# Forgetting-attention layer followed by an RWKV-7 layer with adaptive modulation

A Trainium2 kernel in Tile, and a series of changes to it. Each change is traced through the code, then its result is given.

The first layer streams weight tiles from DRAM, splits them into float32r high and low parts and projects with three matmuls per 128-row weight slice into 512-column PSUM banks; it then does gated softmax attention head pair by head pair. The second layer runs one main loop over 74 projection tiles of 16 steps each, and every step calls `fl.tick()`, which runs generator tasks from a heap in order of their start times. Those tasks build low-rank gates, keys and 32-by-32 inverses, then `stage` prepares each head pair and `chain` runs its eight-chunk recurrence. `InOrder` with `pe.on` set keeps TensorE instructions in the order in which the code issues them. Intermediate tensors pass through DRAM tiles such as `rTd`, `qtd` and `ypd`, so a consumer is ordered behind its producer only when the producer's store is issued first.

## The inputs

The reference program's inputs, by name, type and shape:

~~~text
x: float32 [1, 512, 2048]
c: float32 [1, 2048]
norm_w: float32 [2, 2048]
w_mod: float32 [2, 2048, 6144]
b_mod: float32 [2, 6144]
fox_w_in: float32 [1, 2048, 8224]
fox_b_f: float32 [1, 32]
fox_q_norm_w: float32 [1, 64]
fox_k_norm_w: float32 [1, 64]
fox_w_out: float32 [1, 2048, 2048]
rwkv_mu: float32 [1, 6, 2048]
rwkv_w_in: float32 [1, 4, 2048, 2048]
rwkv_w0: float32 [1, 2048]
rwkv_w1: float32 [1, 2048, 96]
rwkv_w2: float32 [1, 96, 2048]
rwkv_a0: float32 [1, 2048]
rwkv_a1: float32 [1, 2048, 96]
rwkv_a2: float32 [1, 96, 2048]
rwkv_v0: float32 [1, 2048]
rwkv_v1: float32 [1, 2048, 64]
rwkv_v2: float32 [1, 64, 2048]
rwkv_k_k: float32 [1, 2048]
rwkv_k_a: float32 [1, 2048]
rwkv_r_k: float32 [1, 32, 64]
rwkv_lnx_w: float32 [1, 2048]
rwkv_lnx_b: float32 [1, 2048]
rwkv_w_out: float32 [1, 2048, 2048]
~~~

## The kernel

This version passes the check below.

~~~python
from contextlib import ExitStack
from heapq import heappop, heappush
import numpy as np
import concourse.bass as bass
import concourse.tile as tile
from concourse import mybir
from concourse.masks import make_identity
F = mybir.dt.float32
R = mybir.dt.float32r
AF = mybir.ActivationFunctionType
OP = mybir.AluOpType
AX = mybir.AxisListType
PSUM = bass.MemoryType.PSUM
DRAM = bass.MemoryType.DRAM
P = 128
T = 512
D = 2048
KT = D // P
H = 32
DH = 64
C = 64
NCH = T // C
LW, LA_, LV = 96, 96, 64
NS0 = 32 + 6 * P
NS1 = 6 * P
NL = LW + LA_ + LV
EDEC = float(np.exp(-0.5))
LN2 = float(np.log(2.0))
V_NW, V_BM, V_MU = 0, 2, 8
V_W0, V_A0, V_V0, V_KK, V_KA, V_RK, V_LW, V_LB = 14, 15, 16, 17, 18, 19, 20, 21
NV = 22
def wtiles(w):
    n = w.shape[1] // P
    return np.ascontiguousarray(w.reshape(KT, P, n, P).transpose(2, 1, 0, 3))
def lay(x, c, norm_w, w_mod, b_mod, fox_w_in, fox_b_f, fox_q_norm_w, fox_k_norm_w,
        fox_w_out, rwkv_mu, rwkv_w_in, rwkv_w0, rwkv_w1, rwkv_w2, rwkv_a0, rwkv_a1,
        rwkv_a2, rwkv_v0, rwkv_v1, rwkv_v2, rwkv_k_k, rwkv_k_a, rwkv_r_k, rwkv_lnx_w,
        rwkv_lnx_b, rwkv_w_out):
    ac = np.ascontiguousarray
    o = {}
    o["xT"] = ac(x[0].T).reshape(KT, P, T)
    o["c"] = ac(c)
    o["wmodT"] = ac(w_mod.transpose(0, 2, 1)).reshape(2, 48, P, D)
    wi = fox_w_in[0]
    fw = wtiles(wi[:, :4 * D])
    o["wq"], o["wk"], o["wv"], o["wz"] = (fw[i * KT:(i + 1) * KT] for i in range(4))
    st = [wi[:, 4 * D:]]
    for j in range(2):
        for i in range(3):
            st.append(wi[:, i * D + j * P:i * D + (j + 1) * P])
    o["wst0"] = ac(np.concatenate(st, 1).reshape(KT, P, NS0))
    o["wo0"] = wtiles(fox_w_out[0])
    o["wst1"] = ac(rwkv_w_in[0, 1][:, :NS1].reshape(KT, P, NS1))
    o["lora"] = ac(np.concatenate([rwkv_w1[0], rwkv_a1[0], rwkv_v1[0]], 1).reshape(KT, P, NL))
    o["wr"], o["wk1"], o["wv1"], o["wz1"] = (wtiles(rwkv_w_in[0, i]) for i in range(4))
    o["wo1"] = wtiles(rwkv_w_out[0])
    o["w2"], o["a2"], o["v2"] = rwkv_w2[0], rwkv_a2[0], rwkv_v2[0]
    rows = [norm_w, b_mod.reshape(6, D), rwkv_mu[0], rwkv_w0, rwkv_a0, rwkv_v0, rwkv_k_k,
            rwkv_k_a, rwkv_r_k.reshape(1, D), rwkv_lnx_w, rwkv_lnx_b]
    o["vecs"] = ac(np.concatenate(rows, 0).reshape(NV, KT, P).transpose(2, 0, 1))
    o["qkw"] = ac(np.stack([np.tile(fox_q_norm_w[0], 2), np.tile(fox_k_norm_w[0], 2)], 1))
    o["bf"] = ac(fox_b_f.T)
    return {k: ac(v, dtype=np.float32) for k, v in o.items()}
class InOrder:
    def __init__(self, tc, engine):
        self.tc, self.engine, self.on, self.last = tc, engine, False, None
    def __getattr__(self, name):
        f = getattr(self.engine, name)
        def issue(*a, **k):
            with ExitStack() as s:
                if self.on and self.last is not None:
                    s.enter_context(self.tc.issue_after(self.last.ins))
                self.last = f(*a, **k)
            return self.last
        return issue
class Flow:
    def __init__(self):
        self.u, self.n, self.heap = 0, 0, []
    def start(self, at, task):
        self.n += 1
        heappush(self.heap, (at, self.n, task))
    def tick(self):
        while self.heap and self.heap[0][0] <= self.u:
            at, _, task = heappop(self.heap)
            d = next(task, None)
            if d is not None:
                self.start(at + d, task)
        self.u += 1
    def drain(self):
        while self.heap:
            self.tick()
def body(ctx, tc, a, out, dbg=None, stop=0):
    nc = tc.nc
    act, dve, pool, sp = nc.scalar, nc.vector, nc.gpsimd, nc.sync
    pe = InOrder(tc, nc.tensor)
    dbg = dbg or {}
    cp = ctx.enter_context(tc.tile_pool(name="cp", bufs=1))
    wp = ctx.enter_context(tc.tile_pool(name="wp", bufs=3))
    cur = {}
    ast = ExitStack()
    ctx.callback(ast.close)
    def act_pool(name, bufs):
        ast.close()
        cur["a"] = ast.enter_context(tc.tile_pool(name=name, bufs=bufs, side="right",
                                                   reuse_waits="tile"))
    pst = ExitStack()
    ctx.callback(pst.close)
    def psum(name, **tags):
        pst.close()
        cur["p"] = pst.enter_context(tc.tile_pool(name=name, bufs=1, space=PSUM,
                                                  reuse_waits="tile"))
        cur["t"] = tags
        assert sum(tags.values()) <= 8
    dr = ctx.enter_context(tc.tile_pool(name="dr", bufs=1, space=DRAM))
    def bank(tag, bufs=None):
        return cur["p"].tile([P, T], F, tag=tag, bufs=cur["t"][tag], name=tag)
    vecs = cp.tile([P, NV, KT], F, name="vecs")
    sp.dma_start(vecs, a["vecs"])
    qkw = cp.tile([P, 2], F, name="qkw")
    sp.dma_start(qkw, a["qkw"])
    bf = cp.tile([32, 1], F, name="bf")
    sp.dma_start(bf, a["bf"])
    ident = cp.tile([P, P], F, name="ident")
    make_identity(nc, ident)
    blk = cp.tile([P, P], F, name="blk")
    pool.memset(blk, 0.0)
    pool.memset(blk[0:64, 0:64], 1.0 / DH)
    pool.memset(blk[64:128, 64:128], 1.0 / DH)
    onesD = cp.tile([P, P], F, name="onesD")
    pool.memset(onesD, 1.0 / D)
    eps = cp.tile([P, 1], F, name="eps")
    pool.memset(eps, 1e-6)
    one = cp.tile([P, 1], F, name="one")
    pool.memset(one, 1.0)
    qwn = cp.tile([P, 1], F, name="qwn")
    pool.tensor_scalar(qwn, qkw[:, 0:1], DH ** -0.5, None, op0=OP.mult)
    bsc = cp.tile([P, 2, KT], F, name="bsc")
    for l in range(2):
        pool.tensor_scalar(bsc[:, l, :], vecs[:, V_BM + 3 * l + 1, :], 1.0, None, op0=OP.add)
    omu = cp.tile([P, 6, KT], F, name="omu")
    pool.tensor_scalar(omu, vecs[:, V_MU:V_MU + 6, :], -1.0, 1.0, op0=OP.mult, op1=OP.add)
    mraw = cp.tile([P, 6, KT], F, name="mraw")
    shift = cp.tile([P, 2, KT], F, name="shift")
    scale = cp.tile([P, 2, KT], F, name="scale")
    gate = cp.tile([P, 2, KT], F, name="gate")
    lneps = cp.tile([P, 1], F, name="lneps")
    pool.memset(lneps, 64e-5)
    lnb = cp.tile([P, 1], F, name="lnb")
    pool.memset(lnb, 10.0 * LN2)
    rmask = cp.tile([P, NCH, C], F, name="rmask")
    pool.memset(rmask, 1.0)
    pool.memset(rmask[:, :, 0:1], 0.0)
    center = cp.tile([P, P], F, name="center")
    pool.tensor_tensor(out=center, in0=ident, in1=blk, op=OP.subtract)
    mk = cp.tile([P, 2, C], F, name="mk")
    pool.memset(mk, 1.0)
    for h in range(2):
        for i in range(2):
            m = mk[64 * h:64 * h + 64, i, :]
            pool.affine_select(out=m, in_=m, pattern=[[1, C]], compare_op=OP.is_ge, fill=0.0,
                               base=i - 1, channel_multiplier=-1)
    vfT = dr.tile([KT, P, T], F, name="vfT")
    x1d = dr.tile([KT, P, T], F, name="x1d")
    qrow = dr.tile([2, H, T], F, name="qrow")
    krow = dr.tile([2, H, T], F, name="krow")
    h1d = dr.tile([KT, P, T + 1], F, name="h1d")
    eId = dr.tile([KT, P, NCH * (C + 1)], F, name="eId")
    atd = dr.tile([KT, P, NCH, C], F, name="atd")
    bkd = dr.tile([KT, P, 2, NCH, C], F, name="bkd")
    qtd = dr.tile([KT, P, NCH, C], F, name="qtd")
    mld = dr.tile([4, P, 32, 32], F, name="mld")
    qld = dr.tile([4, P, 32, 32], F, name="qld")
    kTd = dr.tile([KT, P, T], F, name="kTd")
    ipd = dr.tile([KT, P, T], F, name="ipd")
    aad = dr.tile([KT, P, T], F, name="aad")
    svd = dr.tile([KT, P, T], F, name="svd")
    rTd = dr.tile([KT, P, T], F, name="rTd")
    vvd = dr.tile([KT, P, T], F, name="vvd")
    vtd = dr.tile([KT, T, P], F, name="vtd")
    ypd = dr.tile([KT, P, T], F, name="ypd")
    gd = dr.tile([KT, P, T], F, name="gd")
    def act_hi(hi, src):
        act.activation(hi, src, AF.Copy)
    def split(hi, lo, src):
        act_hi(hi, src)
        dve.tensor_tensor(out=lo, in0=src, in1=hi, op=OP.subtract)
    def new_act(k):
        hi = cur["a"].tile([P, T], R, tag="hi", name="hi")
        lo = cur["a"].tile([P, T], R, tag="lo", name="lo")
        return hi, lo
    def wload(src, nk, m, tag="", pool_=None, bufs=None):
        q = pool_ or wp
        raw = q.tile([P, nk, m], F, tag="raw" + tag, name="raw", bufs=bufs or (2 if q is wp else None))
        sp.dma_start(raw, src)
        hi = q.tile([P, nk, m], R, tag="whi" + tag, name="whi", bufs=bufs)
        lo = q.tile([P, nk, m], R, tag="wlo" + tag, name="wlo", bufs=bufs)
        split(hi, lo, raw)
        return hi, lo
    def mm3(o, w, k, x, first, last, m0=0, m1=P):
        wh, wl = w
        xh, xl = x
        pe.matmul(o, wh[:, k, m0:m1], xh, start=first, stop=False)
        pe.matmul(o, wl[:, k, m0:m1], xh, start=False, stop=False)
        pe.matmul(o, wh[:, k, m0:m1], xl, start=False, stop=last)
    def proj(src, A):
        o = bank("pj")
        for h in range(2):
            w = wload(src[:, 8 * h:8 * h + 8, :], 8, P)
            for k in range(8):
                mm3(o, w, k, A[8 * h + k], h == 0 and k == 0, h == 1 and k == 7)
        return o
    def mod_unit(mp, cb, l, part, t):
        w = mp.tile([P, D], F, tag="wm", name="wm")
        sp.dma_start(w, a["wmodT"][l, part * KT + t])
        i = part
        acc = mraw[:, 3 * l + i, t:t + 1]
        dve.tensor_tensor_reduce(out=w, in0=w, in1=cb, scale=1.0, scalar=0.0, op0=OP.mult,
                                 op1=OP.add, accum_out=acc)
        if part == 0:
            pool.tensor_scalar(shift[:, l, t:t + 1], acc, vecs[:, V_BM + 3 * l, t:t + 1], None,
                               op0=OP.add)
        elif part == 1:
            pool.tensor_scalar(scale[:, l, t:t + 1], acc, bsc[:, l, t:t + 1],
                               vecs[:, V_NW + l, t:t + 1], op0=OP.add, op1=OP.mult)
        else:
            pool.tensor_scalar(gate[:, l, t:t + 1], acc, vecs[:, V_BM + 3 * l + 2, t:t + 1],
                               None, op0=OP.add)
    def silu_c(mp):
        cb = mp.tile([P, D], F, name="cb", bufs=1)
        sp.dma_start(cb, a["c"].broadcast_to([P, D]))
        i = act.activation(cb, cb, AF.Silu)
        return cb, i
    def table(name, after):
        with tc.issue_after(after.ins):
            i = act.preload_act_table_set(name)
        return tc.issue_after(i.ins)
    def mix(q, hp, n, k, to):
        m = q.tile([P, T], F, tag="m", name="m")
        act.activation(m, hp[:, 1:], AF.Copy, scale=omu[:, n, k:k + 1])
        dve.scalar_tensor_tensor(out=m, in0=hp[:, 0:T], scalar=vecs[:, V_MU + n, k:k + 1],
                                 in1=m, op0=OP.mult, op1=OP.add)
        split(to[0], to[1], m)
    def rstd_of(q, src, e, ev, tag, refine=True, bufs=None):
        r = q.tile([P, T], F, tag=tag, name=tag, bufs=bufs)
        act.activation(r, src, AF.Ln, bias=e)
        act.activation(r, r, AF.Exp, scale=-0.5)
        if refine:
            u = q.tile([P, T], F, tag=tag + "u", name=tag + "u")
            dve.scalar_tensor_tensor(out=u, in0=src, scalar=ev, in1=r, op0=OP.add, op1=OP.mult)
            dve.scalar_tensor_tensor(out=u, in0=u, scalar=-0.5, in1=r, op0=OP.mult, op1=OP.mult)
            dve.scalar_tensor_tensor(out=r, in0=u, scalar=1.5, in1=r, op0=OP.add, op1=OP.mult)
        return r
    A = []
    act_pool("ap0", 16)
    psum("ps0", pj=3, ss=1, S=2, tr=1, pv=1)
    with ExitStack() as s0:
        rp = s0.enter_context(tc.tile_pool(name="rp0", bufs=1, reuse_waits="tile"))
        with tc.tile_pool(name="st0", bufs=2, reuse_waits="tile") as q, tc.tile_pool(name="mod0", bufs=2, reuse_waits="tile") as mp:
            cb, i = silu_c(mp)
            s0.enter_context(table("natural_log_exp_and_others", i))
            xs = []
            ss = bank("ss")
            for k in range(KT):
                x = rp.tile([P, T], F, tag=f"r{k}", name=f"x{k}")
                sp.dma_start(x, a["xT"][k])
                xs.append(x)
                sq = q.tile([P, T], F, tag="sq", name="sq")
                act.activation(sq, x, AF.Square)
                pe.matmul(ss, onesD, sq, start=k == 0, stop=k == KT - 1)
            rstd = rstd_of(q, ss, eps, 1e-6, "rs0")
            tags = ["tr", "pj", "pj", "pj", "S", "S", "pv"]
            st = [bank(t) for t in tags]
            cols = [(0, 32)] + [(32 + i * P, 32 + (i + 1) * P) for i in range(6)]
            for k in range(KT):
                mod_unit(mp, cb, 0, 1, k)
                mod_unit(mp, cb, 0, 0, k)
                w = wload(a["wst0"][k:k + 1].rearrange("k p n -> p k n"), 1, NS0, "s", q)
                xn = q.tile([P, T], F, tag="xn", name="xn")
                dve.tensor_tensor(out=xn, in0=xs[k], in1=rstd, op=OP.mult)
                dve.tensor_scalar(xn, xn, scale[:, 0, k:k + 1], shift[:, 0, k:k + 1],
                                  op0=OP.mult, op1=OP.add)
                A.append(new_act(k))
                split(A[k][0], A[k][1], xn)
                for o, (m0, m1) in zip(st, cols):
                    mm3(o[0:m1 - m0, :], w, 0, A[k], k == 0, k == KT - 1, m0, m1)
        og = [rp.tile([P, T], F, tag=f"r{k}", name=f"og{k}") for k in range(KT)]
        def gates(fp, q):
            u = q.tile([32, T], F, tag="u", name="u", bufs=1)
            act.activation(u, fp[0:32], AF.Identity, bias=bf)
            e = q.tile([32, T], F, tag="e", name="e", bufs=1)
            act.activation(e, u, AF.Abs)
            act.activation(e, e, AF.Exp, scale=-1.0)
            act.activation(e, e, AF.Ln, bias=one[0:32])
            lf = q.tile([32, T], F, tag="lf", name="lf", bufs=1)
            dve.scalar_tensor_tensor(out=lf, in0=u, scalar=0.0, in1=e, op0=OP.min,
                                     op1=OP.subtract)
            on = q.tile([32, T], F, tag="on", name="on", bufs=1)
            pool.memset(on, 1.0)
            cum = q.tile([32, T], F, tag="cum", name="cum", bufs=1)
            dve.tensor_tensor_scan(out=cum, data0=on, data1=lf, initial=0.0, op0=OP.mult,
                                   op1=OP.add)
            ncum = q.tile([32, T], F, tag="ncum", name="ncum", bufs=1)
            pool.tensor_scalar(ncum, cum, -1.0, None, op0=OP.mult)
            sp.dma_start(qrow[0], on)
            sp.dma_start(qrow[1], cum)
            sp.dma_start(krow[0], ncum)
            sp.dma_start(krow[1], on)
        with tc.tile_pool(name="fg", bufs=1, reuse_waits="tile") as q:
            gates(st[0], q)
        with tc.tile_pool(name="at", bufs=2, reuse_waits="tile") as q:
            cmask = q.tile([P, T], F, name="cmask", bufs=1)
            pool.memset(cmask, 0.0)
            pool.affine_select(out=cmask[:, T - P:], in_=cmask[:, T - P:], pattern=[[-1, P]],
                               compare_op=OP.is_ge, fill=-1e30, base=0, channel_multiplier=1)
            def qknorm(o, wcol, rows, j, tag):
                sq = q.tile([P, T], F, tag="sq", name="sq")
                act.activation(sq, o, AF.Square)
                ss = bank("ss")
                pe.matmul(ss, blk, sq, start=True, stop=True)
                r = rstd_of(q, ss, eps, 1e-6, "rs")
                t = q.tile([66, 2, T], F, tag=tag, name=tag)
                for h in range(2):
                    s = slice(64 * h, 64 * h + 64)
                    dve.scalar_tensor_tensor(out=t[0:64, h, :], in0=o[s], scalar=wcol[s],
                                             in1=r[s], op0=OP.mult, op1=OP.mult)
                sp.dma_start(t[64:66, :, :], rows[:, 2 * j:2 * j + 2, :])
                return t
            def values(o, j):
                vT = q.tile([P, T], F, tag="vT", name="vT")
                act.activation(vT, o, AF.Copy)
                sp.dma_start(vfT[j], vT)
                tr = bank("tr")
                for i in range(4):
                    pe.transpose(tr[:, i * P:(i + 1) * P], vT[:, i * P:(i + 1) * P], ident)
                v = q.tile([P, 4, P], F, tag="vt", name="vt")
                dve.tensor_copy(v, tr.rearrange("p (i c) -> p i c", i=4))
                return v
            def attend(j, qa, ka, v):
                pT = []
                for h in range(2):
                    pr = q.tile([P, 10 * P], F, tag="pr", name="pr")
                    off = [0, 1, 3, 6]
                    for i in range(4):
                        n = P * (i + 1)
                        S = bank("S")
                        pe.matmul(S[:, :n], qa[:, h, i * P:(i + 1) * P], ka[:, h, :n],
                                  start=True, stop=True)
                        Sm = q.tile([P, T], F, tag="Sm", name="Sm")
                        mx = q.tile([P, 3], F, tag="mx", name="mx", bufs=4)
                        dve.tensor_tensor_reduce(out=Sm[:, :n], in0=S[:, :n],
                                                 in1=cmask[:, T - n:], scale=1.0,
                                                 scalar=-3e38, op0=OP.add, op1=OP.max,
                                                 accum_out=mx[:, 0:1])
                        pool.tensor_scalar(mx[:, 1:2], mx[:, 0:1], -1.0, 1.0, op0=OP.mult, op1=OP.mult)
                        pi = pr[:, off[i] * P:off[i] * P + n]
                        act.activation(pi, Sm[:, :n], AF.Exp, bias=mx[:, 1:2],
                                       accum_out=mx[:, 2:3])
                        rc = q.tile([P, 1], F, tag="rc", name="rc", bufs=4)
                        dve.reciprocal(rc, mx[:, 2:3])
                        pool.tensor_scalar(pi, pi, rc, 1.0, op0=OP.mult, op1=OP.mult)
                    ts = []
                    for b in range(4):
                        tr = bank("tr")
                        m = T - b * P
                        for i in range(b, 4):
                            pe.transpose(tr[:, (i - b) * P:(i - b + 1) * P],
                                         pr[:, (off[i] + b) * P:(off[i] + b + 1) * P], ident)
                        t = q.tile([P, m], F, tag=f"pT{h}{b}", name="pT", bufs=1)
                        if b % 2:
                            dve.tensor_copy(t, tr[:, :m])
                        else:
                            act.activation(t, tr[:, :m], AF.Copy)
                        ts.append(t)
                    pT.append(ts)
                pv = bank("pv")
                for b in range(4):
                    for h in range(2):
                        pe.matmul(pv[64 * h:64 * h + 64, b * P:], v[:, b, 64 * h:64 * h + 64],
                                  pT[h][b], start=b == 0, stop=b == 3, skip_group_check=True)
                act.activation(og[j], pv, AF.Copy)
            for j in range(KT):
                if j < 2:
                    oq, ok, ov = st[1 + 3 * j:4 + 3 * j]
                else:
                    oq = proj(a["wq"][j], A)
                    ok = proj(a["wk"][j], A)
                    ov = proj(a["wv"][j], A)
                qa = qknorm(oq, qwn, qrow, j, "qa")
                ka = qknorm(ok, qkw[:, 1:2], krow, j, "ka")
                v = values(ov, j)
                attend(j, qa, ka, v)
        x1 = []
        with tc.tile_pool(name="oz", bufs=2, reuse_waits="tile") as q, tc.tile_pool(name="mod1", bufs=2, reuse_waits="tile") as mp:
            cb, _ = silu_c(mp)
            for j in range(KT):
                mod_unit(mp, cb, 0, 2, j)
                mod_unit(mp, cb, 1, 1, j)
                o = proj(a["wz"][j], A)
                z = q.tile([P, T], F, tag="z", name="z")
                act.activation(z, o, AF.Silu)
                dve.tensor_tensor(out=og[j], in0=og[j], in1=z, op=OP.mult)
            G = []
            for k in range(KT):
                G.append(new_act(k))
                split(G[k][0], G[k][1], og[k])
            acc = q.tile([P, T], F, name="acc", bufs=1)
            for j in range(KT):
                mod_unit(mp, cb, 1, 0, j)
                mod_unit(mp, cb, 1, 2, j)
                xr = q.tile([P, T], F, tag="xr", name="xr")
                sp.dma_start(xr, a["xT"][j])
                o = proj(a["wo0"][j], G)
                x = rp.tile([P, T], F, tag=f"r{j}", name=f"x1{j}")
                dve.scalar_tensor_tensor(out=x, in0=o, scalar=gate[:, 0, j:j + 1], in1=xr,
                                         op0=OP.mult, op1=OP.add)
                sp.dma_start(x1d[j], x)
                x1.append(x)
                if "x1" in dbg:
                    sp.dma_start(dbg["x1"][j], x)
                if j == 0:
                    act.activation(acc, x, AF.Square)
                else:
                    sq = q.tile([P, T], F, tag="sq", name="sq")
                    act.activation(sq, x, AF.Square)
                    pool.tensor_tensor(out=acc, in0=acc, in1=sq, op=OP.add)
            ss = bank("ss")
            pe.matmul(ss, onesD, acc, start=True, stop=True)
            rstd1 = rstd_of(rp, ss, eps, 1e-6, "rs1")
        if stop == 1:
            return
        act_pool("ap1", 18)
        psum("ps1", pj=2, S=2, x=2, y=2)
        A = []
        ks = [bank(t) for t in ("pj", "pj", "x", "x", "S", "S")]
        with tc.tile_pool(name="st1", bufs=2, reuse_waits="tile") as q:
            for k in range(KT):
                xn = q.tile([P, T], F, tag="xn", name="xn")
                dve.tensor_tensor(out=xn, in0=x1[k], in1=rstd1, op=OP.mult)
                hp = q.tile([P, T + 1], F, tag="hp", name="hp")
                pool.memset(hp[:, 0:1], 0.0)
                dve.tensor_scalar(hp[:, 1:], xn, scale[:, 1, k:k + 1], shift[:, 1, k:k + 1],
                                  op0=OP.mult, op1=OP.add)
                sp.dma_start(h1d[k], hp)
                w = wload(a["wst1"][k:k + 1].rearrange("k p n -> p k n"), 1, NS1, "s", q)
                A.append(new_act(k))
                mix(q, hp, 2, k, A[k])
                for i, o in enumerate(ks):
                    mm3(o, w, 0, A[k], k == 0, k == KT - 1, i * P, (i + 1) * P)
    def col(v, j):
        return vecs[:, v, j:j + 1]
    def load(q, src, tag, shape=(P, T), bufs=None):
        t = q.tile(list(shape), F, tag=tag, name=tag, bufs=bufs)
        sp.dma_start(t, src)
        return t
    def c3(t):
        return t.rearrange("p (c t) -> p c t", c=NCH)
    pe.on = True
    fl = Flow()
    NK = KT - len(ks)
    UV = NK * KT
    UR = UV + KT * KT
    UZ = UR + KT * KT
    UO = UZ + KT * KT
    UE = UO + KT * KT
    mq = ctx.enter_context(tc.tile_pool(name="mq", bufs=2, reuse_waits="tile"))
    pools = ExitStack()
    ctx.callback(pools.close)
    q = pools.enter_context(tc.tile_pool(name="kq", bufs=2, reuse_waits="tile"))
    tables = ExitStack()
    ctx.callback(tables.close)
    def mixed(n, to):
        for k in range(KT):
            hp = load(mq, h1d[k], "hp", (P, T + 1), bufs=3)
            yield 0.9
            to.append(new_act(k))
            mix(mq, hp, n, k, to[k])
            yield 0.1
    def keep(o, j):
        t = mq.tile([P, T], F, tag="z", name="kt")
        act.activation(t, o, AF.Copy)
        yield 1
        sp.dma_start(kTd[j], t)
    lspan = ((0, LW), (LW, LW + LA_), (LW + LA_, NL))
    lb, la = [], []
    def lora_k(q, k):
        if k == 0:
            lb.extend(bank(t) for t in "SSy")
        hp = load(mq, h1d[k], "hp", (P, T + 1), bufs=3)
        w = wload(a["lora"][k:k + 1].rearrange("k p n -> p k n"), 1, NL, "l", q)
        yield 2
        ts = []
        for n in (1, 4, 3):
            t = (q.tile([P, T], R, tag=f"mh{n}", name="mh"),
                 q.tile([P, T], R, tag=f"ml{n}", name="ml"))
            mix(mq, hp, n, k, t)
            ts.append(t)
        yield 6
        for t, o, (m0, m1) in zip(ts, lb, lspan):
            mm3(o[0:m1 - m0, :], w, 0, t, k == 0, k == KT - 1, m0, m1)
            yield 1
    def lora_act(q):
        for o, (m0, m1), fn, nm in zip(lb, lspan, (AF.Tanh, AF.Copy, AF.Copy), "wav"):
            t = q.tile([m1 - m0, T], F, tag="t", name="t", bufs=1)
            act.activation(t, o[0:m1 - m0], fn)
            h = q.tile([m1 - m0, T], R, tag=nm + "h", name=nm + "h", bufs=1)
            l = q.tile([m1 - m0, T], R, tag=nm + "l", name=nm + "l", bufs=1)
            split(h, l, t)
            la.append((h, l))
        yield 0
    def lora_up(q, j, n):
        s = slice(j * P, (j + 1) * P)
        nm, rows, v = (("w2", LW, V_W0), ("a2", LA_, V_A0), ("v2", LV, V_V0))[n]
        raw = load(q, a[nm][:, s], "w2r", (rows, P), bufs=6)
        wh = q.tile([rows, P], R, tag="w2h", name="w2h", bufs=6)
        wl = q.tile([rows, P], R, tag="w2l", name="w2l", bufs=6)
        yield 3
        split(wh, wl, raw)
        yield 1.5
        x = la[n]
        o = bank("x")
        pe.matmul(o, wh, x[0], start=True, stop=False)
        pe.matmul(o, wl, x[0], start=False, stop=False)
        pe.matmul(o, wh, x[1], start=False, stop=True)
        t = q.tile([P, T], F, tag="sig", name="sig", bufs=3)
        i = act.activation(t, o, AF.Sigmoid, bias=col(v, j))
        if n == 0:
            ip = q.tile([P, T], F, tag="ip", name="ip")
            dve.tensor_tensor_scan(out=ip, data0=rmask.rearrange("p c t -> p (c t)"),
                                   data1=t, initial=0.0, op0=OP.mult, op1=OP.add)
            t = ip
        yield 1.5
        sp.dma_start((ipd, aad, svd)[n][j], t)
        if (j, n) == (KT - 1, 2):
            tables.enter_context(table("natural_log_exp_and_others", i))
    def values(j, o):
        sv = load(vq, svd[j], "sv")
        vv = load(vq, vfT[j], "vf")
        yield 0
        dve.tensor_tensor(out=vv, in0=vv, in1=o, op=OP.subtract)
        dve.tensor_tensor(out=vv, in0=vv, in1=sv, op=OP.mult)
        dve.tensor_tensor(out=vv, in0=vv, in1=o, op=OP.add)
        yield 5
        sp.dma_start(vvd[j], vv)
        tr = bank("y")
        for i in range(4):
            pe.transpose(tr[:, i * P:(i + 1) * P], vv[:, i * P:(i + 1) * P], ident)
        vt = vq.tile([P, 4, P], F, tag="vt", name="vt")
        act.activation(vt, tr.rearrange("p (i c) -> p i c", i=4), AF.Copy)
        yield 2
        sp.dma_start(vtd[j].rearrange("(i p) c -> p i c", i=4), vt)
    gabs = {}
    def keys(q, j):
        ip = load(q, ipd[j], "ip", bufs=2)
        aa = load(q, aad[j], "aa", bufs=2)
        kt = load(q, kTd[j], "kt", bufs=2)
        yield 4
        eI = q.tile([P, NCH, C + 1], F, tag="eI", name="eI")
        pool.memset(eI[:, :, 0:1], 1.0)
        act.activation(eI[:, :, 1:], c3(ip), AF.Exp, scale=-EDEC)
        sq = q.tile([P, T], F, tag="sq", name="sq")
        act.activation(sq, kt, AF.Square, scale=col(V_KK, j))
        eN = q.tile([P, NCH, C], F, tag="eN", name="eN")
        act.activation(eN, c3(ip), AF.Exp, scale=EDEC)
        yield 4
        sp.dma_start(eId[j], eI.rearrange("p c t -> p (c t)"))
        ss = bank("y")
        pe.matmul(ss, blk, sq, start=True, stop=True)
        t = q.tile([P, T], F, tag="t", name="t")
        dve.tensor_scalar(t, ss, 1e-24 / DH, None, op0=OP.max)
        act.activation(t, t, AF.Ln, scale=2.0 ** 26)
        act.activation(t, t, AF.Exp, scale=-0.5, bias=lnb)
        kk = q.tile([P, NCH, C], F, tag="kk", name="kk")
        dve.scalar_tensor_tensor(out=kk, in0=c3(kt), scalar=col(V_KK, j), in1=c3(t),
                                 op0=OP.mult, op1=OP.mult)
        at = q.tile([P, NCH, C], F, tag="at", name="at", bufs=2)
        dve.scalar_tensor_tensor(out=at, in0=kk, scalar=-1.0, in1=eI[:, :, 0:C],
                                 op0=OP.mult, op1=OP.mult)
        bk = q.tile([P, 2, NCH, C], F, tag="bk", name="bk")
        dve.tensor_tensor(out=kk, in0=kk, in1=c3(aa), op=OP.mult)
        dve.tensor_tensor(out=bk[:, 0], in0=kk, in1=eN, op=OP.mult)
        dve.tensor_scalar(aa, aa, -1.0, col(V_KA, j), op0=OP.add, op1=OP.mult)
        dve.scalar_tensor_tensor(out=kk, in0=c3(aa), scalar=1.0, in1=c3(kt), op0=OP.add,
                                 op1=OP.mult)
        dve.tensor_tensor(out=bk[:, 1], in0=kk, in1=eN, op=OP.mult)
        yield 9
        sp.dma_start(atd[j], at)
        gab = q.tile([P, 2, 4, C], F, tag="gab", name="gab", bufs=10)
        for h in range(2):
            s = slice(64 * h, 64 * h + 64)
            g = bank("S")
            for c in range(4):
                pe.matmul(g[:, c * P:(c + 1) * P],
                          bk[s, 0, 2 * c:2 * c + 2].rearrange("p c t -> p (c t)"),
                          at[s, 2 * c:2 * c + 2].rearrange("p c t -> p (c t)"),
                          start=True, stop=True)
            g3 = g.rearrange("p (c t) -> p c t", c=4)
            act.activation(gab[0:64, h], g3[0:64, :, 0:C], AF.Copy)
            dve.tensor_copy(gab[64:128, h], g3[64:128, :, C:P])
            yield 1
        gabs[j] = gab
        yield 1
        sp.dma_start(bkd[j], bk)
        for p in range(2):
            for b in range(2):
                r = 64 * p + 32 * b
                l = 32 * (j % 4) + 16 * p + 8 * b
                sp.dma_start(mld[j // 4, l:l + 8].rearrange("c s t -> s c t"),
                             gab[r:r + 32, :, :, 32 * b:32 * b + 32].rearrange(
                                 "s h c t -> s (h c) t"))
        if j % 4 == 3:
            fl.start(fl.u + 1, invert(q, j // 4))
            for i in range(4):
                fl.start(fl.u + INV + 4 * i, inverse(q, j - 3 + i))
    def invert(q, grp):
        m = q.tile([P, 32, 32], F, tag="lane", name="lane")
        pool.dma_start(m, mld[grp])
        for s in range(1, 31):
            n = 31 - s
            t = q.tile([P, s, n], F, tag="lt", name="lt")
            pool.tensor_tensor(out=t, in0=m[:, 0:s, s:s + 1].broadcast_to([P, s, n]),
                               in1=m[:, s:s + 1, s + 1:].broadcast_to([P, s, n]),
                               op=OP.mult)
            pool.tensor_tensor(out=m[:, 0:s, s + 1:], in0=m[:, 0:s, s + 1:], in1=t,
                               op=OP.add)
        pool.affine_select(out=m, in_=m, pattern=[[-1, 32], [1, 32]],
                           compare_op=OP.is_ge, fill=0.0, base=-1, channel_multiplier=0)
        pool.memset(m.rearrange("p s t -> p (s t)")[:, 0:1024:33], 1.0)
        pool.dma_start(qld[grp], m)
        yield 0
    def inverse(q, j):
        gab = gabs.pop(j)
        qt = q.tile([P, NCH, C], F, tag="qt", name="qt", bufs=4)
        ga = gab.rearrange("p h c t -> p (h c) t")
        for p in range(2):
            r = 64 * p
            dve.memset(qt[r + 32:r + 64, :, 0:32], 0.0)
            for b in range(2):
                l = 32 * (j % 4) + 16 * p + 8 * b
                rr = r + 32 * b
                pool.dma_start(qt[rr:rr + 32, :, 32 * b:32 * b + 32],
                               qld[j // 4, l:l + 8].rearrange("c s t -> s c t"))
        yield 8
        t11 = q.tile([P, NCH, 32], F, tag="t11", name="t11", bufs=2)
        for p in range(2):
            r = 64 * p
            dve.transpose(t11[r:r + 32], qt[r:r + 32, :, 0:32])
        yield 2
        u = bank("x")
        us = q.tile([P, NCH, 32], F, tag="us", name="us", bufs=2)
        for p in range(2):
            r = 64 * p
            for c in range(NCH):
                pe.matmul(u[r + 32:r + 64, c * 32:c * 32 + 32],
                          ga[r:r + 32, c, 32:64], t11[r:r + 32, c, :],
                          start=True, stop=True, tile_position=(r, r + 32))
            act.activation(us[r + 32:r + 64], u[r + 32:r + 64, 0:256].rearrange(
                "p (c t) -> p c t", c=NCH), AF.Copy)
            yield 1
        yield 2
        x = bank("x")
        for p in range(2):
            r = 64 * p
            for c in range(NCH):
                pe.matmul(x[r:r + 32, c * 32:c * 32 + 32], us[r + 32:r + 64, c, :],
                          qt[r + 32:r + 64, c, 32:64], start=True, stop=True,
                          tile_position=(r + 32, r))
            act.activation(qt[r:r + 32, :, 32:64], x[r:r + 32, 0:256].rearrange(
                "p (c t) -> p c t", c=NCH), AF.Copy)
            yield 1
        yield 2
        for p in range(2):
            for h in range(2):
                sp.dma_start(qtd[j, 64 * h:64 * h + 64, p::2, :],
                             qt[64 * p:64 * p + 64, 4 * h:4 * h + 4, :])
    HS = (slice(0, 64), slice(64, 128))
    OS = (slice(64, 128), slice(0, 64))
    QP, GP, staged, yd = [], [], {}, set()
    def stage(q, j):
        L = [q.tile([P, NCH, 2, C], F, tag=f"L{h}", name=f"L{h}", bufs=2) for h in range(2)]
        SV = [q.tile([P, NCH, C], F, tag=f"SV{h}", name=f"SV{h}", bufs=2)
              for h in range(2)]
        qp, gp = QP[j % 2], GP[j % 2]
        bk = q.tile([P, NCH, 2, C], F, tag="bk", name="bk", bufs=2)
        eI = q.tile([P, NCH, C + 1], F, tag="eI", name="eI", bufs=2)
        sp.dma_start(eI.rearrange("p c t -> p (c t)"), eId[j])
        rt = load(q, rTd[j], "rt", bufs=2)
        for i in range(2):
            sp.dma_start(bk[0:64, :, i, :], bkd[j][0:64, i])
            sp.dma_start(bk[64:128, :, i, :], bkd[j][64:128, 1 - i])
        vv = load(q, vvd[j], "vv", bufs=1)
        for h in range(2):
            s, t = HS[h], OS[h]
            sp.dma_start(L[h][s, :, 0, :], atd[j][s])
            sp.dma_start(SV[h][t], vtd[j][:, s].rearrange("(c t) d -> t c d", c=NCH))
            pool.memset(SV[h][s, 0, :], 0.0)
            sp.dma_start(qp[h][s], qtd[j][s])
        yield 8
        dec = q.tile([P, NCH], F, tag="dec", name="dec", bufs=2)
        pool.tensor_copy(dec, eI[:, :, C])
        rv = c3(rt)
        prk = q.tile([P, NCH, C], F, tag="sq", name="prk", bufs=2)
        for h in range(2):
            s = HS[h]
            dve.tensor_tensor(out=L[h][s, :, 1, :], in0=rv[s], in1=eI[s, :, 1:], op=OP.mult)
            dve.scalar_tensor_tensor(out=prk[s], in0=L[h][s, :, 1, :],
                                     scalar=vecs[s, V_RK, j:j + 1],
                                     in1=bk[s, :, 1 - h, :], op0=OP.mult, op1=OP.mult)
        yield 4
        bo = bank("S")
        pe.matmul(bo, blk, prk.rearrange("p c t -> p (c t)"), start=True, stop=True)
        bv = q.tile([P, T], F, tag="bv", name="bv", bufs=2)
        dve.scalar_tensor_tensor(out=bv, in0=bo, scalar=float(DH), in1=vv, op0=OP.mult,
                                 op1=OP.mult)
        yield 2
        for cc in range(2):
            for h in range(2):
                s, t = HS[h], OS[h]
                g = bank("S")
                for c in range(4):
                    pe.matmul(g[:, c * P:(c + 1) * P],
                              bk[s, 4 * cc + c].rearrange("p a t -> p (a t)"),
                              L[h][s, 4 * cc + c].rearrange("p a t -> p (a t)"),
                              start=True, stop=True)
                g3 = g.rearrange("p (c n) -> p c n", c=4)
                dve.tensor_tensor(
                    out=L[h][t, 4 * cc:4 * cc + 4].rearrange("p c a t -> p c (a t)"),
                    in0=g3[t], in1=mk[t].rearrange("p a t -> p (a t)").unsqueeze(
                        1).broadcast_to([64, 4, P]), op=OP.mult)
                dve.tensor_tensor(out=gp[h][s, 4 * cc:4 * cc + 4], in0=g3[s, :, C:],
                                  in1=mk[s, 1:2, :].broadcast_to([64, 4, C]), op=OP.mult)
                yield 2
        for i in range(2):
            pool.tensor_tensor(out=bk[:, :, i, :], in0=bk[:, :, i, :],
                               in1=eI[:, :, C:C + 1].broadcast_to([P, NCH, C]), op=OP.mult)
        yield 4
        tok = []
        for h in range(2):
            s = HS[h]
            tr = bank("S")
            for c in range(NCH):
                pe.transpose(tr[:, c * C:(c + 1) * C],
                             bk[s, c].rearrange("p a t -> p (a t)"), ident[s, s])
            t = q.tile([P, NCH, C], F, tag=f"tok{h}", name="tok", bufs=2)
            act.activation(t, c3(tr), AF.Copy)
            tok.append(t)
            yield 1
        staged[j] = L, SV, qp, gp, dec, bv, tok
    def chain(q, j):
        L, SV, qp, gp, dec, bv, tok = staged.pop(j)
        y = bank("y")
        for c in range(NCH):
            last = c == NCH - 1
            x = bank("x")
            for h in range(2):
                pe.matmul(x[HS[h], 0:C], L[h][:, c, 0, :], SV[h][:, c, :],
                          start=True, stop=True, skip_group_check=True)
            xs = q.tile([P, C], F, tag="xs", name="xs", bufs=3)
            dve.tensor_copy(xs, x[:, 0:C])
            for h in range(2):
                s = HS[h]
                pe.matmul(y[s, c * C:(c + 1) * C], SV[h][:, c, :], L[h][:, c, 1, :],
                          start=True, stop=False, skip_group_check=True)
                if not last:
                    pool.tensor_scalar(SV[h][s, c + 1, :], SV[h][s, c, :], dec[s, c:c + 1],
                                       1.0, op0=OP.mult, op1=OP.mult)
            yield HOP
            for h in range(2):
                pe.matmul(x[HS[h], C:2 * C], qp[h][:, c, :], xs, start=True, stop=True,
                          skip_group_check=True)
            for h in range(2):
                dve.tensor_copy(SV[h][HS[h], c, :], x[HS[h], C:2 * C])
            yield HOP
            if not last:
                for h in range(2):
                    pe.matmul(x[HS[h], 2 * C:3 * C], tok[h][:, c, :], SV[h][:, c, :],
                              start=True, stop=True, skip_group_check=True)
                for h in range(2):
                    s = HS[h]
                    dve.tensor_tensor(out=SV[h][s, c + 1, :], in0=SV[h][s, c + 1, :],
                                      in1=x[s, 2 * C:3 * C], op=OP.add)
            for h in range(2):
                pe.matmul(y[HS[h], c * C:(c + 1) * C], SV[h][:, c, :], gp[h][:, c, :],
                          start=False, stop=True, skip_group_check=True)
            if not last:
                yield HOP
        ys = q.tile([P, T], F, tag="ys", name="ys")
        act.activation(ys, y, AF.Copy)
        if "y" in dbg:
            sp.dma_start(dbg["y"][j], ys)
        yield 2
        d = bank("S")
        pe.matmul(d, center, ys, start=True, stop=True)
        dc = q.tile([P, T], F, tag="ys", name="dc")
        act.activation(dc, d, AF.Copy)
        sq = q.tile([P, T], F, tag="sq", name="sq", bufs=2)
        act.activation(sq, d, AF.Square)
        yield 3
        vr = bank("S")
        pe.matmul(vr, blk, sq, start=True, stop=True)
        r = rstd_of(q, vr, lneps, 64e-5, "sq", False, bufs=2)
        dve.scalar_tensor_tensor(out=dc, in0=dc, scalar=col(V_LW, j), in1=r, op0=OP.mult,
                                 op1=OP.mult)
        dve.scalar_tensor_tensor(out=dc, in0=dc, scalar=col(V_LB, j), in1=bv, op0=OP.add,
                                 op1=OP.add)
        yield 4
        sp.dma_start(ypd[j], dc)
        yd.add(j)
    def recept(j, o):
        t = mq.tile([P, T], F, tag="z", name="r")
        act.activation(t, o, AF.Copy)
        yield 1
        sp.dma_start(rTd[j], t)
    def gated(j, o):
        z = mq.tile([P, T], F, tag="z", name="z")
        act.activation(z, o, AF.Silu)
        assert j in yd
        yp = load(mq, ypd[j], "yp", bufs=1)
        dve.tensor_tensor(out=z, in0=z, in1=yp, op=OP.mult)
        yield 2
        sp.dma_start(gd[j], z)
    def gated_act(to):
        for k in range(KT):
            g = load(mq, gd[k], "hp", bufs=3)
            yield 0.9
            to.append(new_act(k))
            split(to[k][0], to[k][1], g)
            yield 0.1
    def output(j, o):
        x = load(mq, x1d[j], "m")
        dve.scalar_tensor_tensor(out=x, in0=o, scalar=gate[:, 1, j:j + 1], in1=x,
                                 op0=OP.mult, op1=OP.add)
        sp.dma_start(out[j], x)
        yield 0
    HOP = 1.17
    INV = 40
    PAIR = 28.3
    U_LORA, U_UP, U_KEYS = 1, 86, 132
    def open_keys():
        nonlocal vq
        pools.close()
        kp = pools.enter_context(tc.tile_pool(name="kp", bufs=1, reuse_waits="tile"))
        vq = pools.enter_context(tc.tile_pool(name="vp", bufs=2, reuse_waits="tile"))
        for j in range(KT):
            fl.start(fl.u + 13.5 * j, keys(kp, j))
        yield 0
    def open_pairs():
        pools.close()
        rk = pools.enter_context(tc.tile_pool(name="rk", bufs=1, reuse_waits="tile"))
        for i in range(2):
            QP.append([rk.tile([P, NCH, C], F, name=f"QP{i}{h}") for h in range(2)])
            GP.append([rk.tile([P, NCH, C], F, name=f"GP{i}{h}") for h in range(2)])
            for h in range(2):
                pool.memset(QP[i][h][OS[h]], 0.0)
                pool.memset(GP[i][h][OS[h]], 0.0)
        for j in range(KT):
            fl.start(UR + (46 + PAIR * (j - 1) if j else 17), stage(rk, j))
            fl.start(UR + 46 + PAIR * j, chain(rk, j))
        yield 0
    vq = None
    for j, o in enumerate(ks):
        fl.start(0, keep(o, j))
    for k in range(KT):
        fl.start(U_LORA + 4.5 * k, lora_k(q, k))
    fl.start(U_LORA + 4.5 * KT + 10, lora_act(q))
    for j in range(KT):
        for n in range(3):
            fl.start(U_UP + 0.8 * (3 * j + n), lora_up(q, j, n))
    fl.start(U_KEYS, open_keys())
    fl.start(UR + 16, open_pairs())
    Av, Ar, Az, G = [], [], [], []
    fl.start(UV - 16 + 2, mixed(3, Av))
    fl.start(UR - 16 + 2, mixed(0, Ar))
    fl.start(UZ - 16 + 2, mixed(5, Az))
    fl.start(UO - 16 + 2, gated_act(G))
    tiles = [(a["wk1"][j], A, lambda j, o: keep(o, j), j) for j in range(KT - NK, KT)]
    tiles += [(a["wv1"][j], Av, values, j) for j in range(KT)]
    tiles += [(a["wr"][j], Ar, recept, j) for j in range(KT)]
    tiles += [(a["wz1"][j], Az, gated, j) for j in range(KT)]
    tiles += [(a["wo1"][j], G, output, j) for j in range(KT)]
    halves = [(t[0], h) for t in tiles for h in range(2)]
    ws = []
    def fetch():
        if halves:
            src, h = halves.pop(0)
            ws.append(wload(src[:, 8 * h:8 * h + 8, :], 8, P))
    fetch()
    for src, acts, done, j in tiles:
        o = bank("pj")
        for k in range(KT):
            if k % 8 == 0:
                fetch()
                w = ws.pop(0)
            fl.tick()
            mm3(o, w, k % 8, acts[k], k == 0, k == KT - 1)
        t = done(j, o)
        next(t)
        fl.start(fl.u, t)
    fl.drain()
def build(nc, arrays, dbg=(), stop=0):
    a = {k: nc.dram_tensor("in_" + k, v.shape, mybir.dt.from_np(v.dtype),
                           kind="ExternalInput").ap() for k, v in arrays.items()}
    out = nc.dram_tensor("out_0_dram", (KT, P, T), F, kind="ExternalOutput").ap()
    d = {k: nc.dram_tensor("dbg_" + k, s, F, kind="ExternalOutput").ap() for k, s in dbg}
    with tile.TileContext(nc) as tc, ExitStack() as ctx:
        body(ctx, tc, a, out, d, stop)
    return out
def kernel(**inputs):
    import concourse.bacc as bacc
    from concourse.bass_utils import run_bass_kernel_spmd
    arrays = lay(**{k: np.asarray(v) for k, v in inputs.items()})
    nc = bacc.Bacc("TRN2", target_bir_lowering=False, num_devices=1)
    build(nc, arrays)
    r = run_bass_kernel_spmd(nc, [{"in_" + k: v for k, v in arrays.items()}], core_ids=[0])
    o = r.results[0]["out_0_dram"]
    return np.ascontiguousarray(o.reshape(D, T).T)[None]
~~~

## The check

Each version is built for the chip and then run in the instruction-level simulator with its race detector on. The run must end, and the outputs must be finite and agree with the reference within bounds. A version can fail by a data race (a PSUM bank conflict among them), a semaphore race, a deadlock, NaN or inf, wrong values, a read of memory that it has not written, or a refusal by the build. The simulator fills memory that was never written with NaN and refuses most reads of bytes that still belong to an earlier tile. Tile gives a tile its slot at its first write; tiles of one tag take their slots in the order in which the code first writes them, while other ready work may be reordered; a deadlock over slots is found when the kernel is built.

## Change 1, to the kernel above

~~~diff
--- before.py
+++ after.py
@@ -429,7 +429,7 @@
         if stop == 1:
             return
         act_pool("ap1", 18)
-        psum("ps1", pj=2, S=2, x=2, y=2)
+        psum("ps1", pj=2, S=4, x=2)
         A = []
         ks = [bank(t) for t in ("pj", "pj", "x", "x", "S", "S")]
         with tc.tile_pool(name="st1", bufs=2, reuse_waits="tile") as q:
@@ -484,7 +484,7 @@
     lb, la = [], []
     def lora_k(q, k):
         if k == 0:
-            lb.extend(bank(t) for t in "SSy")
+            lb.extend(bank("S") for _ in range(3))
         hp = load(mq, h1d[k], "hp", (P, T + 1), bufs=3)
         w = wload(a["lora"][k:k + 1].rearrange("k p n -> p k n"), 1, NL, "l", q)
         yield 2
@@ -541,7 +541,7 @@
         dve.tensor_tensor(out=vv, in0=vv, in1=o, op=OP.add)
         yield 5
         sp.dma_start(vvd[j], vv)
-        tr = bank("y")
+        tr = bank("S")
         for i in range(4):
             pe.transpose(tr[:, i * P:(i + 1) * P], vv[:, i * P:(i + 1) * P], ident)
         vt = vq.tile([P, 4, P], F, tag="vt", name="vt")
@@ -563,7 +563,7 @@
         act.activation(eN, c3(ip), AF.Exp, scale=EDEC)
         yield 4
         sp.dma_start(eId[j], eI.rearrange("p c t -> p (c t)"))
-        ss = bank("y")
+        ss = bank("S")
         pe.matmul(ss, blk, sq, start=True, stop=True)
         t = q.tile([P, T], F, tag="t", name="t")
         dve.tensor_scalar(t, ss, 1e-24 / DH, None, op0=OP.max)
@@ -674,7 +674,7 @@
                              qt[64 * p:64 * p + 64, 4 * h:4 * h + 4, :])
     HS = (slice(0, 64), slice(64, 128))
     OS = (slice(64, 128), slice(0, 64))
-    QP, GP, staged, yd = [], [], {}, set()
+    QP, GP, staged = [], [], {}
     def stage(q, j):
         L = [q.tile([P, NCH, 2, C], F, tag=f"L{h}", name=f"L{h}", bufs=2) for h in range(2)]
         SV = [q.tile([P, NCH, C], F, tag=f"SV{h}", name=f"SV{h}", bufs=2)
@@ -804,7 +804,6 @@
                                  op1=OP.add)
         yield 4
         sp.dma_start(ypd[j], dc)
-        yd.add(j)
     def recept(j, o):
         t = mq.tile([P, T], F, tag="z", name="r")
         act.activation(t, o, AF.Copy)
@@ -813,7 +812,6 @@
     def gated(j, o):
         z = mq.tile([P, T], F, tag="z", name="z")
         act.activation(z, o, AF.Silu)
-        assert j in yd
         yp = load(mq, ypd[j], "yp", bufs=1)
         dve.tensor_tensor(out=z, in0=z, in1=yp, op=OP.mult)
         yield 2
@@ -831,9 +829,9 @@
                                  op0=OP.mult, op1=OP.add)
         sp.dma_start(out[j], x)
         yield 0
-    HOP = 1.17
+    HOP = 1.2
     INV = 40
-    PAIR = 28.3
+    PAIR = 29.5
     U_LORA, U_UP, U_KEYS = 1, 86, 132
     def open_keys():
         nonlocal vq
@@ -845,6 +843,7 @@
         yield 0
     def open_pairs():
         pools.close()
+        psum("ps3", pj=2, S=2, x=2, y=2)
         rk = pools.enter_context(tc.tile_pool(name="rk", bufs=1, reuse_waits="tile"))
         for i in range(2):
             QP.append([rk.tile([P, NCH, C], F, name=f"QP{i}{h}") for h in range(2)])
@@ -853,8 +852,8 @@
                 pool.memset(QP[i][h][OS[h]], 0.0)
                 pool.memset(GP[i][h][OS[h]], 0.0)
         for j in range(KT):
-            fl.start(UR + (46 + PAIR * (j - 1) if j else 17), stage(rk, j))
-            fl.start(UR + 46 + PAIR * j, chain(rk, j))
+            fl.start(UR + 18 + PAIR * max(j - 1, 0) + (14 if j > 1 else 0), stage(rk, j))
+            fl.start(UR + 50 + PAIR * j, chain(rk, j))
         yield 0
     vq = None
     for j, o in enumerate(ks):
~~~

The change moves the early `y` banks to a four-bank `S` tag, opens PSUM pool `ps3` in `open_pairs`, raises `HOP` and `PAIR`, reschedules `stage` and `chain`, and removes `yd` with its assert. Two things are to be checked: whether every `stage` loads `rTd[j]` only after `recept` has issued its store, and whether every `chain` issues its store to `ypd[j]` before `gated` loads it.

`recept(j)` issues its store to `rTd[j]` in tick 432+16j. `stage(0)` and `stage(1)` both start at UR+18 = 434, so `stage(1)` loads `rTd[1]` before its store in tick 448. `chain(j)` stores `ypd[j]` at 466+29.5j+23·1.2+9, which is 945.1 for j = 15, while `gated` loads it at 928. Both faults load unwritten DRAM, which only a run exposes; the build comes first.

`o = bank("pj")` for `a["wr"][1]` comes from `ps1`, then tick 432 runs `open_pairs`. `ps1` and `ps3` each count eight banks, all of PSUM. In tick 446 `stage(0)` issues the matmul into `bo` from `ps3`, and `pe.on` puts k = 14 and 15 into `o` behind it.

`bo` waits for a bank of `ps1`, whose only tile with accesses still to come is `o`; `o` waits for the matmuls behind `bo`. So `stage(0)` never frees its one `vv` slot, for which `stage(1)` waits, and weight halves with reads still to come fill the three `whi` slots. The circle is closed.

Verdict: it deadlocks.

Result: the version deadlocked.

~~~text
DeadlockException: Deadlock detected!
Tile vv_15086 (needed by I-15087, InstDMACopy from kernel.py::453) is waiting for a slot of tag 'vv' (without tag= or offset=, a tile's tag is its name) of pool 'rk' (bufs=1); all of that tag's slots are held by vv_15063.
Tile SV0_15461 (needed by I-15476, InstMemset from kernel.py::695) is waiting for a slot of tag 'SV0' (without tag= or offset=, a tile's tag is its name) of pool 'rk' (bufs=2); all of that tag's slots are held by SV0_15052, SV0_15075.
Tile SV1_15462 (needed by I-15480, InstMemset from kernel.py::695) is waiting for a slot of tag 'SV1' (without tag= or offset=, a tile's tag is its name) of pool 'rk' (bufs=2); all of that tag's slots are held by SV1_15053, SV1_15076.
[cut]
~~~

## Change 2, to the kernel above

~~~diff
--- before.py
+++ after.py
@@ -845,6 +845,7 @@
         yield 0
     def open_pairs():
         pools.close()
+        psum("ps3", pj=2, S=2, x=2, y=2)
         rk = pools.enter_context(tc.tile_pool(name="rk", bufs=1, reuse_waits="tile"))
         for i in range(2):
             QP.append([rk.tile([P, NCH, C], F, name=f"QP{i}{h}") for h in range(2)])
@@ -853,8 +854,8 @@
                 pool.memset(QP[i][h][OS[h]], 0.0)
                 pool.memset(GP[i][h][OS[h]], 0.0)
         for j in range(KT):
-            fl.start(UR + (46 + PAIR * (j - 1) if j else 17), stage(rk, j))
-            fl.start(UR + 46 + PAIR * j, chain(rk, j))
+            fl.start(UR + 18 + PAIR * max(j - 1, 0) + (14 if j > 1 else 0), stage(rk, j))
+            fl.start(UR + 50 + PAIR * j, chain(rk, j))
         yield 0
     vq = None
     for j, o in enumerate(ks):
~~~

The change opens a new PSUM pool `ps3` inside `open_pairs` and gives `stage` and `chain` new start times, with `stage` leading its `chain` by a different interval. Two things are to be checked: whether every `stage(j)` loads `rTd[j]` only after `recept` has issued its store, and whether `stage(j)` writes `QP[j % 2]` and `GP[j % 2]` only after `chain(j - 2)` has issued its last reads of them.

`recept(1)` issues its store to `rTd[1]` in tick 448, but `stage(0)` and `stage(1)` both start at 434, so `stage(1)` loads `rTd[1]` unwritten. `chain(0)` starts at 466 and last reads `QP[0]` at 466+22·1.17 = 491.74, while `stage(2)` rewrites it from 476.3. `GP[0]` is safe: chunks 4 to 7 are rewritten from 494.3, after 492.91. Those two faults spoil values in a run; the build comes first.

`o = bank("pj")` for `a["wr"][1]` comes from `ps1`; then tick 432 runs `open_pairs`, and `ps3` claims the same eight banks. In tick 446 `stage(0)` issues the matmul into `bo`, and `pe.on` holds k = 14 and 15 into `o` behind it. `bo` waits for a `ps1` bank, and the one `ps1` tile with accesses to come is `o`, which waits for those matmuls.

The one `vv` slot stays with `stage(0)` while `stage(1)` wants it. A later circle exists too: `stage(2)` needs an `L0` slot, yet its `bo` (tick 489) precedes `chain(0)`'s last `L[h]` reads (tick 491).

Verdict: it deadlocks.

Result: the version deadlocked.

~~~text
DeadlockException: Deadlock detected!
Tile vv_15086 (needed by I-15087, InstDMACopy from kernel.py::453) is waiting for a slot of tag 'vv' (without tag= or offset=, a tile's tag is its name) of pool 'rk' (bufs=1); all of that tag's slots are held by vv_15063.
Tile SV0_15449 (needed by I-15464, InstMemset from kernel.py::695) is waiting for a slot of tag 'SV0' (without tag= or offset=, a tile's tag is its name) of pool 'rk' (bufs=2); all of that tag's slots are held by SV0_15052, SV0_15075.
Tile SV1_15450 (needed by I-15468, InstMemset from kernel.py::695) is waiting for a slot of tag 'SV1' (without tag= or offset=, a tile's tag is its name) of pool 'rk' (bufs=2); all of that tag's slots are held by SV1_15053, SV1_15076.
[cut]
~~~

## Change 3, to the kernel above

~~~diff
--- before.py
+++ after.py
@@ -813,7 +813,6 @@
     def gated(j, o):
         z = mq.tile([P, T], F, tag="z", name="z")
         act.activation(z, o, AF.Silu)
-        assert j in yd
         yp = load(mq, ypd[j], "yp", bufs=1)
         dve.tensor_tensor(out=z, in0=z, in1=yp, op=OP.mult)
         yield 2
@@ -831,9 +830,9 @@
                                  op0=OP.mult, op1=OP.add)
         sp.dma_start(out[j], x)
         yield 0
-    HOP = 1.17
+    HOP = 1.2
     INV = 40
-    PAIR = 28.3
+    PAIR = 29.5
     U_LORA, U_UP, U_KEYS = 1, 86, 132
     def open_keys():
         nonlocal vq
~~~

The change removes `assert j in yd` from `gated`, raises `HOP` from 1.17 to 1.2 and raises `PAIR` from 28.3 to 29.5. Two things are to be checked: whether `chain(j)` issues its last reads of `QP[j % 2]` and `GP[j % 2]` before `stage(j + 2)` rewrites them, and whether every `chain(j)` issues its store to `ypd[j]` before `gated` issues its load of it.

`chain(j)` starts at UR+46+29.5j = 462+29.5j. For c = 7 it reads `qp` after 22 hops of 1.2, at 488.4+29.5j, and `gp` after 23, at 489.6+29.5j. `stage(j + 2)` starts at 491.5+29.5j, loads `QP[j % 2]` there and writes `GP[j % 2]` 14 units later. The reads are issued first, so this place holds.

After its 23 hops `chain(j)` yields 2, 3 and 4, so `sp.dma_start(ypd[j], dc)` falls at 462+29.5j+36.6. That is 911.6 for j = 14, run in tick 912, and 941.1 for j = 15, run in tick 942. `gated(j)` is called when tile `a["wz1"][j]` ends, with `fl.u` equal to 688+16j and before that tick: 912 and 928. For j = 13 the store runs in tick 883, ahead of 896.

For j = 14 and 15 the load is issued before the store, and no assert stops it. Dependencies follow issue order, so `yp` takes bytes of `ypd` that nothing has written, which the simulator holds as NaN.

Verdict: it produces NaN or inf.

Result: the version produced NaN or inf.

~~~text
NonfiniteError: ypd_128 has 65536 nan elements, 100%
~~~

## Change 4, to the kernel above

~~~diff
--- before.py
+++ after.py
@@ -674,7 +674,7 @@
                              qt[64 * p:64 * p + 64, 4 * h:4 * h + 4, :])
     HS = (slice(0, 64), slice(64, 128))
     OS = (slice(64, 128), slice(0, 64))
-    QP, GP, staged, yd = [], [], {}, set()
+    QP, GP, staged = [], [], {}
     def stage(q, j):
         L = [q.tile([P, NCH, 2, C], F, tag=f"L{h}", name=f"L{h}", bufs=2) for h in range(2)]
         SV = [q.tile([P, NCH, C], F, tag=f"SV{h}", name=f"SV{h}", bufs=2)
@@ -804,7 +804,6 @@
                                  op1=OP.add)
         yield 4
         sp.dma_start(ypd[j], dc)
-        yd.add(j)
     def recept(j, o):
         t = mq.tile([P, T], F, tag="z", name="r")
         act.activation(t, o, AF.Copy)
@@ -813,7 +812,6 @@
     def gated(j, o):
         z = mq.tile([P, T], F, tag="z", name="z")
         act.activation(z, o, AF.Silu)
-        assert j in yd
         yp = load(mq, ypd[j], "yp", bufs=1)
         dve.tensor_tensor(out=z, in0=z, in1=yp, op=OP.mult)
         yield 2
@@ -853,8 +851,8 @@
                 pool.memset(QP[i][h][OS[h]], 0.0)
                 pool.memset(GP[i][h][OS[h]], 0.0)
         for j in range(KT):
-            fl.start(UR + (46 + PAIR * (j - 1) if j else 17), stage(rk, j))
-            fl.start(UR + 46 + PAIR * j, chain(rk, j))
+            fl.start(UR + (50 + PAIR * (j - 1) if j else 18), stage(rk, j))
+            fl.start(UR + 50 + PAIR * j, chain(rk, j))
         yield 0
     vq = None
     for j, o in enumerate(ks):
~~~

The change removes the set `yd` and its assert, and starts the first `stage` one unit later and every other `stage` and every `chain` four units later. Two things are to be checked: whether every `chain(j)` issues its store to `ypd[j]` before `gated` issues its load of it, and whether `stage(j)` fills `staged[j]` before `chain(j)` pops it.

`chain(j)` starts at UR+50+28.3j = 466+28.3j. It yields `HOP` three times for each of seven chunks and twice for the last, 23·1.17 = 26.91, then 2, 3 and 4, so `sp.dma_start(ypd[j], dc)` falls at 501.91+28.3j. `gated(j)` loads when tile `a["wz1"][j]` ends, at `fl.u` = 688+16j and after tick 687+16j. The margin shrinks with j, so j = 15 is the tightest: the store at 926.41 runs in tick 927, and the load follows that tick's matmuls. The Trainium skill's DMA page says that queue order does not hold back a dependent DMA; the wait derived from the earlier-issued store does, so every load finds written data.

`stage` yields 8, 4, 2, four times 2, 4 and twice 1, in all 28, before `staged[j]` is set. `stage(0)` starts at 434 and ends at 462, ahead of `chain(0)` at 466. For j > 0 it ends at 465.7+28.3j, 0.3 before `chain(j)`. Where both fall in one tick, `heappop` returns the smaller time, so `staged.pop(j)` finds its entry.

Verdict: it passes the check.

Result: the version passed the check.
